# A change to a kernel

A Trainium2 kernel in Tile for eight cores. Each change is traced through the code before it is run; then its result is given, and at the end why.

## The inputs

From the reference program:

~~~python
D_MODEL = 1024
BATCH = 1
SEQ = 512
DEPTH = 1
CHUNK = 64
N_META = 16
HEAD_DIM = 64
N_HEADS = (D_MODEL // 2) // HEAD_DIM
N_KV_HEADS = 2
GQA_RATIO = N_HEADS // N_KV_HEADS
WINDOW = 128
WIN_CHUNKS = WINDOW // CHUNK
D_ATTN = N_HEADS * HEAD_DIM
D_KV = N_KV_HEADS * HEAD_DIM
POOL_WINDOWS = (2, 4, 8, 16)
N_POOL_GROUPS = len(POOL_WINDOWS)
D_POOL = D_MODEL // 2
POOL_GROUP_DIM = D_POOL // N_POOL_GROUPS
D_MIX = D_ATTN + D_POOL
D_IN = D_ATTN + 2 * D_KV + D_POOL
N_EXPERTS = 32
TOP_K = 4
D_EXPERT = D_MODEL
SWIGLU_LIMIT = 7.0
SWIGLU_ALPHA = 1.702
MOE_BLOCK = 256
EPS = 1e-5
NEG = -1e30
kernel_name = "hymba_swa_sink_pool_moe_streaming"
_drawn_inputs = setup_float32
def setup_float32(seed: int = 0) -> dict:
    key = jax.random.key(0)
    ks = jax.random.split(key, 20)
    f32 = jnp.float32
    nrm = lambda k, shape, s: (jax.random.normal(k, shape, f32) * s).astype(f32)
    return {
        "x": nrm(ks[0], (BATCH, SEQ, D_MODEL), 1.0),
        "meta_tokens": nrm(ks[1], (N_META, D_MODEL), 1.0),
        "norm_mix_g": 1.0 + nrm(ks[2], (DEPTH, D_MODEL), 0.02),
        "w_in": nrm(ks[3], (DEPTH, D_MODEL, D_IN), D_MODEL ** -0.5),
        "b_in": nrm(ks[4], (DEPTH, D_IN), 0.02),
        "attn_sinks": nrm(ks[5], (DEPTH, N_HEADS), 0.5),
        "w_pool": nrm(ks[6], (DEPTH, N_POOL_GROUPS, POOL_GROUP_DIM, POOL_GROUP_DIM), POOL_GROUP_DIM ** -0.5),
        "pool_scale": 1.0 + nrm(ks[7], (DEPTH, D_POOL), 0.02),
        "w_out": nrm(ks[8], (DEPTH, D_MIX, D_MODEL), D_MIX ** -0.5),
        "norm_ffn_g": 1.0 + nrm(ks[9], (DEPTH, D_MODEL), 0.02),
        "w_router": nrm(ks[10], (DEPTH, D_MODEL, N_EXPERTS), D_MODEL ** -0.5),
        "b_router": nrm(ks[11], (DEPTH, N_EXPERTS), 0.01),
        "w_gate": nrm(ks[12], (DEPTH, N_EXPERTS, D_MODEL, D_EXPERT), D_MODEL ** -0.5),
        "b_gate": nrm(ks[13], (DEPTH, N_EXPERTS, D_EXPERT), 0.02),
        "w_up": nrm(ks[14], (DEPTH, N_EXPERTS, D_MODEL, D_EXPERT), D_MODEL ** -0.5),
        "b_up": nrm(ks[15], (DEPTH, N_EXPERTS, D_EXPERT), 0.02),
        "w_down": nrm(ks[16], (DEPTH, N_EXPERTS, D_EXPERT, D_MODEL), D_EXPERT ** -0.5),
        "b_down": nrm(ks[17], (DEPTH, N_EXPERTS, D_MODEL), 0.02),
        "norm_final_g": 1.0 + nrm(ks[18], (D_MODEL,), 0.02),
    }
def setup_float32(seed=0):
    import zlib
    import numpy as np
    out = dict(_drawn_inputs(seed))
    spreads = {}
    factors = {'attn_sinks': 6.04, 'b_gate': 7.062, 'b_up': 8.0, 'b_down': 6.756, 'norm_final_g': 2.907}
    for name, (base, spread) in spreads.items():
        noise = np.random.default_rng([zlib.crc32(name.encode()), seed]).standard_normal(out[name].shape)
        drawn = base * np.exp(spread * noise) if base else spread * noise
        out[name] = __import__('jax').numpy.asarray(drawn.astype(out[name].dtype))
    for name, factor in factors.items():
        out[name] = (out[name] * factor).astype(out[name].dtype)
    return out
def setup_inputs():
    return {k: jnp.asarray(v).astype(jnp.bfloat16) for k, v in setup_float32(0).items()}
~~~

## The kernel

This version passes the check below.

~~~python
from concourse import mybir
import concourse.bass as bass
BF = mybir.dt.bfloat16
F32 = mybir.dt.float32
AF = mybir.ActivationFunctionType
OP = mybir.AluOpType
AX = mybir.AxisListType
GROUPS = [list(range(8))]
CAP = 96
NBX = (512 - 1) // CAP
NQ = 4
CH = 256
ENG = mybir.EngineType
NEG = -1.0e30
def input_shard_spec():
    e = ("core_a", "core_b", "hbm")
    s = {}
    for n in ("w_gate", "w_up", "w_down"):
        s[n] = (None, e, None, None)
    for n in ("b_gate", "b_up"):
        s[n] = (None, e, None)
    return s
def kernel(tc, ins, outs):
    nc = tc.nc
    V, S, G, PE = nc.vector, nc.scalar, nc.gpsimd, nc.tensor
    SYNC = mybir.DependencyInfo(mybir.DependencyClass.Sync, mybir.DependencyReason.DATA)
    x, meta = ins["x"], ins["meta_tokens"]
    w_in = ins["w_in"][0].rearrange("(k p) c -> p k c", p=128)
    w_out = ins["w_out"][0].rearrange("(k p) c -> p k c", p=128)
    from contextlib import ExitStack
    es = ExitStack()
    with es:
        cp = es.enter_context(tc.sbuf_pool(name="const", bufs=1))
        wp = es.enter_context(tc.sbuf_pool(name="wring", bufs=18))
        psp = es.enter_context(tc.psum_pool(name="ps", bufs=1))
        rot = [0]
        def ps(p, shape, dt=F32, b=None):
            if b is None:
                b = rot[0] % 8
                rot[0] += 1
            t = psp.tile([128, 512], F32, name="ps", tag=f"b{b}")
            n = 1
            for s_ in shape:
                n *= s_
            v = t[:] if dt == F32 else t[:].bitcast(dt)
            v = v[:p, :n]
            if len(shape) == 2:
                v = v.rearrange("p (a b) -> p a b", a=shape[0])
            elif len(shape) == 3:
                v = v.rearrange("p (a b c) -> p a b c", a=shape[0], b=shape[1])
            return v
        es.enter_context(tc.manual_schedule(engines={
            ENG.PE, ENG.DVE, ENG.Activation, ENG.Pool, ENG.SP}))
        fmsg = cp.tile([64, 1024], BF, name="fmsg")
        gates = cp.tile([64, 32], F32, name="gates")
        evf = cp.tile([128, 4, 1024], BF, name="evf")
        evg = cp.tile([128, 4, 32], F32, name="evg")
        y8 = [cp.tile([64, 8, CH], BF, name=f"y8_{c}") for c in range(4)]
        fin = cp.tile([64, 8, 2, 512], BF, name="fin")
        hres = cp.tile([64, 1024], F32, name="hres")
        gf = cp.tile([64, 1024], BF, name="gf")
        vc2 = cp.tile([128, 76], F32, name="vc2")
        ap_ = tc.sbuf_pool(name="attn", bufs=1)
        ap = ap_.__enter__()
        xo = ap.tile([64, 1024], BF, name="xo")
        xm = ap.tile([80, 1024], BF, name="xm")
        wkv = ap.tile([128, 8, 256], BF, name="wkv")
        wq = ap.tile([128, 8, 512], BF, name="wq")
        wpi = ap.tile([128, 8, 512], BF, name="wpi")
        wo = ap.tile([128, 8, 1024], BF, name="wo")
        vt1 = ap.tile([8, 128], BF, name="vt1")
        vt2 = ap.tile([76, 128], BF, name="vt2")
        brow = ap.tile([1, 768], BF, name="brow")
        mrow = ap.tile([2, 4, 145], BF, name="mrow")
        skt = ap.tile([2, 4], BF, name="skt")
        wpool = ap.tile([128, 4, 128], BF, name="wpool")
        wr = ap.tile([128, 8, 32], BF, name="wr")
        br = ap.tile([64, 32], BF, name="br")
        bd = ap.tile([32, 1024], BF, name="bd")
        stream = []
        def sload(out, in_, eng=None):
            d = (eng or nc.sync).dma_start(out=out, in_=in_)
            if len(stream) >= 4:
                tc.add_manual_dep(d.ins, stream[-4].ins.name, SYNC, reason="queue depth")
            stream.append(d)
            return d
        def sload2(out, in_):
            sload(out[:, 0:4, :], in_[:, 0:4, :])
            sload(out[:, 4:8, :], in_[:, 4:8, :])
        def rows(dst, src):
            nc.sync.dma_start(out=dst, in_=src.rearrange("(k p) -> k p", p=128))
        V.memset(mrow[:], 0.0)
        sload(wq[:, 0:4, 0:256], w_in[:, 0:4, 0:256], nc.scalar)
        sload(wq[:, 4:8, 0:256], w_in[:, 4:8, 0:256], nc.scalar)
        S.dma_start(out=vt1[:], in_=ins["norm_mix_g"][0].rearrange("(k p) -> k p", p=128))
        S.dma_start(out=brow[:], in_=ins["b_in"][:, 0:768])
        pid_s = nc.sync.partition_id()
        nc.sync.dma_start(out=xo[:], in_=x[0, bass.ds(pid_s * 64, 64), :])
        prev = nc.sync.snap(((pid_s + 7) % 8) * 64)
        nc.sync.dma_start(out=xm[16:80, :], in_=x[0, bass.ds(prev, 64), :])
        nc.sync.dma_start(out=xm[0:16, :], in_=meta[:, :])
        sload2(wkv[:], w_in[:, :, 512:768])
        nc.sync.dma_start(out=skt[:], in_=ins["attn_sinks"][0].rearrange("(j h) -> h j", h=2))
        sload2(wq[:, :, 256:512], w_in[:, :, 256:512])
        sload2(wpi[:, :, 0:256], w_in[:, :, 768:1024])
        nc.sync.dma_start(out=wpool[:], in_=ins["w_pool"][0].rearrange("g c e -> c g e"))
        rows(vt2[0:4, :], ins["pool_scale"][0])
        rows(vt2[4:12, :], ins["norm_ffn_g"][0])
        sload2(wpi[:, :, 256:512], w_in[:, :, 1024:1280])
        nc.sync.dma_start(out=vt2[12:44, :], in_=ins["b_gate"][0].rearrange("e (k p) -> (e k) p", p=128))
        nc.sync.dma_start(out=vt2[44:76, :], in_=ins["b_up"][0].rearrange("e (k p) -> (e k) p", p=128))
        sload2(wo[:, :, 0:256], w_out[:, :, 0:256])
        nc.sync.dma_start(out=wr[:], in_=ins["w_router"][0].rearrange("(k p) e -> p k e", p=128))
        sload2(wo[:, :, 256:512], w_out[:, :, 256:512])
        nc.sync.dma_start(out=br[:], in_=ins["b_router"][0:1, :].broadcast_to([64, 32]))
        sload2(wo[:, :, 512:768], w_out[:, :, 512:768])
        nc.sync.dma_start(out=bd[:], in_=ins["b_down"][0])
        sload2(wo[:, :, 768:1024], w_out[:, :, 768:1024])
        nc.sync.dma_start(out=gf[:], in_=ins["norm_final_g"][None, :].broadcast_to([64, 1024]))
        gu = {}
        dn = {}
        wgv = ins["w_gate"][0].rearrange("e (k p) f -> e p k f", p=128)
        wuv = ins["w_up"][0].rearrange("e (k p) f -> e p k f", p=128)
        wdv = ins["w_down"][0].rearrange("e (k p) f -> e p k f", p=128)
        def wtile(src):
            t = wp.tile([128, 8, 256], BF, name="wt", tag="wt")
            sload2(t, src)
            return t
        def load_gu(e, qs):
            for q in qs:
                gu[e, q, 0] = wtile(wgv[e][:, :, q * 256:(q + 1) * 256])
                gu[e, q, 1] = wtile(wuv[e][:, :, q * 256:(q + 1) * 256])
        def load_dn(e):
            for c in range(4):
                dn[c, e] = wtile(wdv[e][:, :, c * CH:(c + 1) * CH])
        load_gu(0, (0, 1, 2, 3))
        load_gu(1, (0,))
        load_dn(0)
        load_gu(1, (1, 2, 3))
        ones = cp.tile([128, 128], BF, name="ones")
        V.memset(ones[:], 1.0)
        ident = cp.tile([128, 128], BF, name="ident")
        G.affine_select(out=ident[:], in_=ones[:], compare_op=OP.is_equal, fill=0.0, base=0,
                        pattern=[[-1, 128]], channel_multiplier=1)
        mhalf = cp.tile([128, 2], F32, name="mhalf")
        V.memset(mhalf[:], -0.5)
        ss = ap.tile([128, 2], F32, name="ss")
        V.memset(ss[:], 1.0)
        ssa = ap.tile([64, 1], F32, name="ssa")
        ssb = ap.tile([80, 1], F32, name="ssb")
        qbd = ap.tile([128, 4, 128], BF, name="qbd")
        V.memset(qbd[:], 0.0)
        ind = ap.tile([2, 128], BF, name="ind")
        G.affine_select(out=ind[:], in_=ones[0:2, :], compare_op=OP.is_ge, fill=0.0, base=0,
                        pattern=[[1, 128]], channel_multiplier=-64)
        G.affine_select(out=ind[:], in_=ind[:], compare_op=OP.is_ge, fill=0.0, base=63,
                        pattern=[[-1, 128]], channel_multiplier=64)
        warm = cp.tile([128, 1], F32, name="warm")
        S.activation(warm[:], mhalf[:, 0:1], AF.Exp)
        upper = cp.tile([128, 128], BF, name="upper")
        G.affine_select(out=upper[:], in_=ones[:], compare_op=OP.is_gt, fill=0.0, base=0,
                        pattern=[[1, 128]], channel_multiplier=-1)
        iota = cp.tile([128, CAP], BF, name="iota")
        G.iota(iota[:], pattern=[[1, CAP]], base=1, channel_multiplier=0,
               allow_small_or_imprecise_dtypes=True)
        identf = cp.tile([128, 128], F32, name="identf")
        G.tensor_copy(identf[:], ident[:])
        mtab = ap.tile([128, 8], F32, name="mtab")
        V.memset(mtab[:], 1.0)
        V.memset(mtab[:, 0:1], 0.0)
        pid_v = nc.vector.partition_id()
        msel = ap.tile([128, 1], F32, name="msel")
        V.tensor_copy(msel[:], mtab[:, bass.ds(pid_v, 1)])
        mneg = ap.tile([128, 1], F32, name="mneg")
        V.tensor_scalar(mneg[:], msel[:], 1.0, -NEG, OP.subtract, OP.mult)
        for j in range(4):
            V.tensor_scalar(mrow[:, j, 80:144], ones[0:2, 0:64], mneg[0:2, :], None, OP.mult)
        cc = es.enter_context(tc.collective(
            replica_groups=GROUPS, sems=10,
            shared_outs=[evf[:], evg[:], fin[:]] + [t[:] for t in y8]))
        uT = ap.tile([128, 8, 144], BF, name="uT")
        def rstd_of(out, s_, n):
            V.tensor_scalar(out, s_, 1.0 / n, 1e-5, OP.mult, OP.add)
            G.tensor_tensor(out, out, mhalf[0:out.shape[0], 0:out.shape[1]], OP.pow)
        wps = ps(128, [128], b=0)
        def spin(n):
            for i in range(n):
                PE.matmul(wps, lhsT=ones[:], rhs=ones[:], start=(i == 0), stop=(i == n - 1))
        def spin_at(n, b):
            t = ps(128, [128], b=b)
            for i in range(n):
                PE.matmul(t, lhsT=ones[:], rhs=ones[:], start=(i == 0), stop=(i == n - 1))
        spin(36)
        gps1 = ps(128, [8], BF, b=1)
        PE.transpose(gps1, vt1[:], ident[0:8, 0:8])
        gmix = ap.tile([128, 8], F32, name="gmix")
        jka = ap.tile([64, 1024], BF, name="jka", tag="hTj")
        jkb = ap.tile([80, 1024], BF, name="jkb", tag="u80")
        S.activation(jka[:], xo[:], AF.Square, accum_out=ssa[:])
        V.scalar_tensor_tensor(jkb[:], xm[:], 1.0, xm[:], OP.mult, OP.mult, accum_out=ssb[:])
        V.tensor_scalar(ss[0:64, 0:1], ssa[:], 1.0 / 1024, 1e-5, OP.mult, OP.add)
        V.tensor_scalar(ss[0:80, 1:2], ssb[:], 1.0 / 1024, 1e-5, OP.mult, OP.add)
        G.tensor_tensor(ss[:], ss[:], mhalf[:], OP.pow)
        V.tensor_copy(gmix[:], gps1)
        brd = ap.tile([1, 2, 2, 64], BF, name="brd")
        V.tensor_copy(brd[:], brow[:, 512:640].rearrange("a (g d) -> a g d", g=2).unsqueeze(2).broadcast_to([1, 2, 2, 64]))
        G.tensor_copy(mrow[:, :, 144], skt[:])
        us = []
        for (xt, n, col) in ((xo, 64, 0), (xm, 80, 1)):
            u = ap.tile([128, 1024], BF, name="u", tag=f"u{n}")
            V.tensor_scalar(u[:n, :], xt[:n, :], ss[:n, col:col + 1], None, OP.mult)
            us.append(u)
        hT = ap.tile([128, 2, 4, 64], F32, name="hT", tag="hTj")
        hps = [ps(128, [4, 64], b=6 + i) for i in range(2)]
        for d in range(8):
            PE.matmul(hps[d // 4][:, d % 4, :], lhsT=xo[:, d * 128:(d + 1) * 128], rhs=ident[0:64, 0:64],
                      start=(d % 4 == 0), stop=False)
        qps = [ps(128, [2, 64], b=2 + i) for i in range(2)]
        kps = ps(128, [2, 144], b=4)
        vpa = ps(80, [2, 128], b=5)
        for t in range(4):
            PE.matmul(qps[t // 2][:, t % 2, :], lhsT=brow[:, t * 128:(t + 1) * 128], rhs=ones[0:1, 0:64],
                      start=(t % 2 == 0), stop=False)
        for i in range(2):
            PE.matmul(vpa[:, i, :], lhsT=ones[0:1, :80], rhs=brow[:, 640:768], start=(i == 0), stop=False)
        for g in range(2):
            PE.matmul(kps[:, g, :], lhsT=brd[:, g, :, :].rearrange("p a b -> p (a b)"),
                      rhs=ones[0:1, 0:1].broadcast_to([1, 144]), start=(g == 0), stop=False)
        spin(14)
        wkd = ap.tile([128, 8, 2, 2, 64], BF, name="wkd")
        for g in range(2):
            G.tensor_copy(wkd[:, :, g, :, :], wkv[:, :, g * 64:g * 64 + 64].unsqueeze(2).broadcast_to([128, 8, 2, 64]))
        for i, (u, n, off) in enumerate(((us[0], 64, 0), (us[1], 80, 64))):
            tp = ps(128, [8, n], BF, b=i)
            for k in range(8):
                PE.transpose(tp[:, k, :], u[:n, k * 128:(k + 1) * 128], ident[:n, :n])
            V.tensor_tensor(uT[:, :, off:off + n], tp, gmix[:].unsqueeze(2).broadcast_to([128, 8, n]), OP.mult)
        for t in range(4):
            for k in range(8):
                PE.matmul(qps[t // 2][:, t % 2, :], lhsT=wq[:, k, t * 128:(t + 1) * 128], rhs=uT[:, k, 0:64],
                          start=False, stop=(k == 7 and t % 2 == 1))
        for g in range(2):
            for k in range(8):
                PE.matmul(kps[:, g, :], lhsT=wkd[:, k, g, :, :].rearrange("p a b -> p (a b)"),
                          rhs=uT[:, k, :], start=False, stop=(k == 7 and g == 1))
        for h in range(2):
            sl = slice(h * 64, h * 64 + 64)
            V.tensor_scalar(qbd[sl, 0:2, sl], qps[0][sl], 0.125, None, OP.mult)
            S.activation(qbd[sl, 2:4, sl], qps[1][sl], AF.Copy, scale=0.125)
        kT = ap.tile([128, 2, 144], BF, name="kT")
        V.tensor_copy(kT[:], kps)
        sps = [ps(128, [2, 145], b=i) for i in range(2)]
        for jj in range(2):
            PE.matmul(sps[jj], lhsT=ind[:], rhs=mrow[:, jj * 2:jj * 2 + 2, :], start=True, stop=False)
        for j in range(4):
            PE.matmul(sps[j // 2][:, j % 2, 0:144], lhsT=qbd[:, j, :], rhs=kT[:, j // 2, :], start=False,
                      stop=(j % 2 == 1))
        nm = ap.tile([128, 4], F32, name="nm")
        den = ap.tile([128, 4], F32, name="den")
        pe_ = ap.tile([128, 4, 145], F32, name="pe_")
        pb = ap.tile([128, 4, 144], BF, name="pb")
        for jj in range(2):
            V.tensor_reduce(nm[:, jj * 2:jj * 2 + 2], sps[jj], AX.X, OP.max, negate=True)
        for j in range(4):
            S.activation(pe_[:, j, :], sps[j // 2][:, j % 2, :], AF.Exp, bias=nm[:, j:j + 1],
                         accum_out=den[:, j:j + 1])
        for i, (n, off) in enumerate(((64, 0), (80, 64))):
            for k in range(8):
                PE.matmul(vpa[0:n, i, :], lhsT=uT[:, k, off:off + n], rhs=wkv[:, k, 128:256], start=False,
                          stop=(k == 7 and i == 1))
        ppss = []
        for gg in range(2):
            pps = ps(128, [2, 144], b=2 + gg)
            for g2 in range(2):
                g = gg * 2 + g2
                for k in range(8):
                    PE.matmul(pps[:, g2, :], lhsT=wpi[:, k, g * 128:(g + 1) * 128], rhs=uT[:, k, :],
                              start=(k == 0 and g2 == 0), stop=(k == 7 and g2 == 1))
            ppss.append(pps)
        vo = ap.tile([64, 2, 2, 64], BF, name="vo")
        vm = ap.tile([80, 2, 2, 64], BF, name="vm")
        pw = ap.tile([128, 4, 80], F32, name="pw")
        pmeta = ap.tile([128, 4, 16], F32, name="pmeta")
        vps2 = ps(128, [76], BF, b=4)
        PE.transpose(vps2, vt2[:], ident[0:76, 0:76])
        tpa = ps(64, [4, 128], BF, b=0)
        tpb = ps(80, [4, 128], BF, b=1)
        def vcopy(eng, vt_, n, i):
            eng(vt_[:], vpa[0:n, i, :].rearrange("p (g d) -> p g d", g=2).unsqueeze(2).broadcast_to([n, 2, 2, 64]))
        vcopy(S.copy, vo, 64, 0)
        vcopy(S.copy, vm, 80, 1)
        for jj in range(2):
            V.reciprocal(den[:, jj * 2:jj * 2 + 2], den[:, jj * 2:jj * 2 + 2])
            for j in (jj * 2, jj * 2 + 1):
                V.tensor_scalar(pb[:, j, :], pe_[:, j, 0:144], den[:, j:j + 1], None, OP.mult)
        for gg in range(2):
            gs = slice(gg * 2, gg * 2 + 2)
            S.copy(pw[:, gs, 16:80], ppss[gg][:, :, 0:64])
            S.copy(pmeta[:, gs, :], ppss[gg][:, :, 64:80])
        def pool_fix(gg):
            gs = slice(gg * 2, gg * 2 + 2)
            V.tensor_tensor(pw[:, gs, 0:16], ppss[gg][:, :, 128:144], pmeta[:, gs, :], OP.subtract)
            V.scalar_tensor_tensor(pw[:, gs, 0:16], pw[:, gs, 0:16], msel[:], pmeta[:, gs, :], OP.mult, OP.add)
        pTa = ap.tile([64, 4, 128], BF, name="pTa")
        pTb = ap.tile([80, 4, 128], BF, name="pTb")
        for j in range(4):
            PE.transpose(tpa[:, j, :], pb[:, j, 0:64], ident[:])
        for j in range(4):
            PE.transpose(tpb[:, j, :], pb[:, j, 64:144], ident[:])
        pool_fix(0)
        V.tensor_copy(pTa[:], tpa)
        S.copy(pTb[:], tpb)
        mixT = ap.tile([128, 8, 64], BF, name="mixT")
        ops_ = [ps(128, [2, 128], b=(5, 0)[i]) for i in range(2)]
        for half, (vv, pT) in enumerate(((vo, pTa), (vm, pTb))):
            for j in range(4):
                g = j // 2
                PE.matmul(ops_[g][:, j % 2, :], lhsT=vv[:, g, :, :].rearrange("p a b -> p (a b)"), rhs=pT[:, j, :],
                          start=(half == 0 and j % 2 == 0), stop=(half == 1 and j % 2 == 1))
        S.copy(vc2[:], vps2)
        pscale = vc2[:, 0:4]
        gffn = vc2[:, 4:12]
        bg = vc2[:, 12:44]
        bu = vc2[:, 44:76]
        pool_fix(1)
        dT = ap.tile([128, 4, 64], BF, name="dT")
        src = pw
        for lvl in range(4):
            w = 2 << lvl
            st = w // 2
            dst = ap.tile([128, 4, 80], F32, name=f"sw{lvl}")
            V.tensor_tensor(dst[:, lvl:4, w - 1:80], src[:, lvl:4, w - 1:80], src[:, lvl:4, w - 1 - st:80 - st], OP.add)
            V.scalar_tensor_tensor(dT[:, lvl, :], dst[:, lvl, 16:80], 1.0 / w, pw[:, lvl, 16:80], OP.mult, OP.subtract)
            src = dst
            if lvl == 0:
                V.tensor_copy(mixT[0:64, 0:2, :], ops_[0][0:64, :, 0:64])
                V.tensor_copy(mixT[64:128, 0:2, :], ops_[0][64:128, :, 64:128])
        S.copy(mixT[0:64, 2:4, :], ops_[1][0:64, :, 0:64])
        S.copy(mixT[64:128, 2:4, :], ops_[1][64:128, :, 64:128])
        def out_proj(ds, ks):
            for d in ds:
                for k in ks:
                    PE.matmul(hps[d // 4][:, d % 4, :], lhsT=wo[:, k, d * 128:(d + 1) * 128], rhs=mixT[:, k, :],
                              start=False, stop=(k == 7 and d % 4 == 3))
        out_proj((0, 1, 2, 3), (0, 1, 2, 3))
        yps = ps(128, [4, 64], b=2)
        for g in range(4):
            PE.matmul(yps[:, g, :], lhsT=wpool[:, g, :], rhs=dT[:, g, :], start=True, stop=True)
        V.tensor_tensor(mixT[:, 4:8, :], yps, pscale.unsqueeze(2).broadcast_to([128, 4, 64]), OP.mult)
        out_proj((4, 5, 6, 7), (0, 1, 2, 3))
        out_proj(range(8), (4, 5, 6, 7))
        wrf = ap.tile([128, 8, 32], F32, name="wrf")
        G.tensor_copy(wrf[:], wr[:])
        sq = ap.tile([128, 2, 4, 64], BF, name="sq")
        hg = ap.tile([128, 2, 4, 64], F32, name="hg")
        hgb = ap.tile([128, 2, 4, 64], BF, name="hgb")
        gfb = lambda i: gffn[:, i * 4:i * 4 + 4].unsqueeze(2).broadcast_to([128, 4, 64])
        V.tensor_tensor(hg[:, 0], hps[0], gfb(0), OP.mult)
        S.activation(sq[:, 1], hps[1], AF.Square)
        S.activation(sq[:, 0], hps[0], AF.Square)
        V.tensor_tensor(hg[:, 1], hps[1], gfb(1), OP.mult)
        V.tensor_copy(hgb[:, 0], hg[:, 0])
        S.copy(hgb[:, 1], hg[:, 1])
        spin_at(6, 5)
        sps1 = ps(64, [8], b=3)
        rps = ps(64, [64], b=0)
        for k in (4, 5, 6, 7, 0, 1, 2, 3):
            PE.matmul(sps1[:, 0:1], lhsT=sq[:, k // 4, k % 4, :], rhs=ones[:, 0:1], start=(k == 4), stop=(k == 3))
        for k in range(8):
            PE.matmul(rps[:, 0:32], lhsT=hg[:, k // 4, k % 4, :], rhs=wrf[:, k, :], start=(k == 0), stop=(k == 7))
        rs = ap.tile([64, 1], F32, name="rs")
        rstd_of(rs[:], sps1[:, 0:1], 1024)
        ftp = [ps(64, [512], BF, b=b) for b in (1, 4)]
        for k in range(8):
            PE.transpose(ftp[k // 4][:, (k % 4) * 128:(k % 4 + 1) * 128], hgb[:, k // 4, k % 4, :], ident[:])
        spin_at(24, 5)
        lg = ap.tile([64, 32], F32, name="lg")
        V.scalar_tensor_tensor(lg[:], rps[:, 0:32], rs[:], br[:], OP.mult, OP.add)
        t8 = ap.tile([64, 8], F32, name="t8")
        V.max(t8[:], lg[:])
        ntop = ap.tile([64, 1], F32, name="ntop")
        V.tensor_scalar(ntop[:], t8[:, 0:1], -1.0, None, OP.mult)
        el = ap.tile([64, 32], F32, name="el")
        S.activation(fmsg[:, 0:512], ftp[0], AF.Copy, scale=rs[:])
        V.tensor_scalar(fmsg[:, 512:1024], ftp[1], rs[:], None, OP.mult)
        S.activation(el[:], lg[:], AF.Exp, bias=ntop[:])
        gden = ap.tile([64, 1], F32, name="gden")
        em = ap.tile([64, 32], F32, name="em")
        V.scalar_tensor_tensor(em[:], lg[:], t8[:, 3:4], el[:], OP.is_ge, OP.mult, accum_out=gden[:])
        V.reciprocal(gden[:], gden[:])
        V.tensor_scalar(gates[:], em[:], gden[:], None, OP.mult)
        inc0 = cc.remote_dma_broadcast_einops(evf[:], fmsg[:], remote_sem=cc.sems[0],
                                              repeat="R (j p) c -> S (R p) j c", sizes={"j": 4})
        inc7 = cc.remote_dma_broadcast_einops(evg[:], gates[:], remote_sem=cc.sems[7],
                                              repeat="R (j p) c -> S (R p) j c", sizes={"j": 4})
        cc.wait_inc(cc.sems[7], inc7, acquire=[evg[:]])
        cc.wait_inc(cc.sems[0], inc0, acquire=[evf[:]])
        V.tensor_copy(hT[:, 0], hps[0])
        S.copy(hT[:, 1], hps[1])
        gT = ap.tile([32, 64], BF, name="gT")
        gtp = ps(32, [64])
        PE.transpose(gtp, gates[:], identf[0:64, 0:64])
        V.tensor_copy(gT[:], gtp)
        for hh in range(2):
            rps2 = ps(64, [512])
            for k in range(4):
                PE.transpose(rps2[:, k * 128:(k + 1) * 128], hT[:, hh, k, :], identf[:])
            S.copy(hres[:, hh * 512:(hh + 1) * 512], rps2)
        for hh in range(2):
            bps = ps(64, [512])
            PE.matmul(bps, lhsT=gT[:], rhs=bd[:, hh * 512:(hh + 1) * 512], start=True, stop=True)
            V.tensor_tensor(hres[:, hh * 512:(hh + 1) * 512], bps, hres[:, hh * 512:(hh + 1) * 512], OP.add)
        load_gu(2, (0,))
        ap_.__exit__(None, None, None)
        mp_ = tc.sbuf_pool(name="moe", bufs=1, reuse_waits="tile")
        mp = es.enter_context(mp_)
        ep = es.enter_context(tc.sbuf_pool(name="act", bufs=2, reuse_waits="tile"))
        gm = mp.tile([128, 4, 4], F32, name="gm")
        V.tensor_copy(gm[:], evg[:, :, bass.ds(pid_v * 4, 4)])
        mk = mp.tile([128, 16], BF, name="mk")
        V.tensor_scalar(mk[:], gm[:].rearrange("p j e -> p (j e)"), 0.0, None, OP.is_gt)
        gmb = mp.tile([128, 16], BF, name="gmb")
        S.activation(gmb[:], gm[:].rearrange("p j e -> p (j e)"), AF.Copy, scale=0.5)
        spin_at(24, 5)
        pps2 = ps(128, [16])
        for j in range(4):
            for i in range(j):
                PE.matmul(pps2[:, j * 4:j * 4 + 4], lhsT=ones[:], rhs=mk[:, i * 4:i * 4 + 4], start=(i == 0), stop=False)
            PE.matmul(pps2[:, j * 4:j * 4 + 4], lhsT=upper[:], rhs=mk[:, j * 4:j * 4 + 4], start=(j == 0), stop=True)
        posp = mp.tile([128, 16], F32, name="posp")
        V.scalar_tensor_tensor(posp[:], pps2, 1.0, mk[:], OP.add, OP.mult)
        pm = mp.tile([128, 4, 4, CAP], BF, name="pm")
        def onehot(e):
            for j in range(4):
                V.tensor_scalar(pm[:, e, j, :], iota[:], posp[:, j * 4 + e:j * 4 + e + 1], None, OP.is_equal)
        hid = mp.tile([128, 4, 8, CAP], BF, name="hid")
        sT = mp.tile([CAP, 4, 512], BF, name="sT")
        gsl = mp.tile([CAP, 4], F32, name="gsl")
        xgs = {}
        def do_gather(xg, pme):
            for hh in range(2):
                gps = ps(128, [4, CAP])
                for k in range(4):
                    for j in range(4):
                        kk = hh * 4 + k
                        PE.matmul(gps[:, k, :], lhsT=evf[:, j, kk * 128:(kk + 1) * 128], rhs=pme[:, j, :],
                                  start=(j == 0), stop=(j == 3))
                if hh == 0:
                    S.copy(xg[:, 0:4, :], gps)
                else:
                    V.tensor_copy(xg[:, 4:8, :], gps)
        def gather(e):
            xgs[e] = ep.tile([128, 8, CAP], BF, name="xg", tag="xg")
            do_gather(xgs[e], pm[:, e])
        def do_gate_up(e, q, xg, wg, wu, hout):
            ups = [ps(128, [2, CAP]) for _ in range(2)]
            for m, w in enumerate((wg, wu)):
                for f in range(2):
                    for k in range(8):
                        PE.matmul(ups[m][:, f, :], lhsT=w[:, k, f * 128:(f + 1) * 128], rhs=xg[:, k, :],
                                  start=(k == 0), stop=(k == 7))
            g1 = ep.tile([128, 2, CAP], BF, name="g1", tag="g1")
            u1 = ep.tile([128, 2, CAP], BF, name="u1", tag="u1")
            th = ep.tile([128, 2, CAP], BF, name="th", tag="th")
            for f in range(2):
                b = e * 8 + q * 2 + f
                V.tensor_scalar(g1[:, f, :], ups[0][:, f, :], bg[:, b:b + 1], 7.0, OP.add, OP.min)
                S.activation(u1[:, f, :], ups[1][:, f, :], AF.Identity, bias=bu[:, b:b + 1])
            S.activation(th[:], g1[:], AF.Tanh, scale=0.851)
            V.tensor_scalar(u1[:], u1[:], 7.0, -7.0, OP.min, OP.max)
            V.scalar_tensor_tensor(g1[:], th[:], 1.0, g1[:], OP.add, OP.mult)
            V.scalar_tensor_tensor(hout, u1[:], 1.0, g1[:], OP.add, OP.mult)
        def gate_up(e, q):
            do_gate_up(e, q, xgs[e], gu[e, q, 0], gu[e, q, 1], hid[:, e, q * 2:q * 2 + 2, :])
        def do_slots(pme, e, sTv, gv):
            tps = ps(CAP, [512], BF)
            for j in range(4):
                PE.transpose(tps[:, j * 128:(j + 1) * 128], pme[:, j, :], ident[:])
            V.tensor_copy(sTv, tps)
            gsp = ps(CAP, [4])
            for j in range(4):
                PE.matmul(gsp[:, 0:1], lhsT=pme[:, j, :], rhs=gmb[:, j * 4 + e:j * 4 + e + 1],
                          start=(j == 0), stop=(j == 3))
            V.tensor_copy(gv, gsp[:, 0:1])
        def scatter_prep(e):
            do_slots(pm[:, e], e, sT[:, e, :], gsl[:, e:e + 1])
        zt = mp.tile([64, 1024], F32, name="zt")
        y_sb = [mp.tile([128, 4, CH], BF, name=f"y{c}") for c in range(4)]
        zs = mp.tile([64, 4], F32, name="zs")
        osb = mp.tile([CAP, 4, 4, CH], BF, name="osb")
        ypart = mp.tile([128, 4, 4, CH], BF, name="ypart")
        zg = mp.tile([64, 1024], F32, name="zg")
        yps_ = {}
        def down(e, c, b=None):
            ops2 = ps(CAP, [CH], b=b)
            for k in range(8):
                PE.matmul(ops2, lhsT=hid[:, e, k, :], rhs=dn[c, e][:, k, :], start=(k == 0), stop=(k == 7))
            S.activation(osb[:, c, e, :], ops2, AF.Copy, scale=gsl[:, e:e + 1])
        def scatter(yp, c, j2, e, start, stop):
            for j1 in range(2):
                j = j2 * 2 + j1
                PE.matmul(yp[:, j1, :], lhsT=sT[:, e, j * 128:(j + 1) * 128], rhs=osb[:, c, e, :],
                          start=(start and j1 == 0), stop=(stop and j1 == 1))
        def evac2(dst, c, pair):
            V.tensor_copy(dst[:, 0:2, :], pair[0])
            S.copy(dst[:, 2:4, :], pair[1])
        def partial(c, second):
            pair = [ps(128, [2, CH]) for _ in range(2)]
            for j2 in range(2):
                if second:
                    PE.matmul(pair[j2], lhsT=ident[:], rhs=ypart[:, c, j2 * 2:j2 * 2 + 2, :], start=True, stop=False)
                    scatter(pair[j2], c, j2, 2, False, True)
                else:
                    scatter(pair[j2], c, j2, 0, True, False)
                    scatter(pair[j2], c, j2, 1, False, True)
            evac2(ypart[:, c], c, pair)
        def combine_pre(c, bb):
            yps_[c] = [ps(128, [2, CH], b=b) for b in bb]
            for j2 in range(2):
                PE.matmul(yps_[c][j2], lhsT=ident[:], rhs=ypart[:, c, j2 * 2:j2 * 2 + 2, :], start=True, stop=False)
        def combine_post(c, bb=None):
            fresh = c not in yps_
            if fresh:
                yps_[c] = [ps(128, [2, CH], b=b) for b in bb]
            for j2 in range(2):
                scatter(yps_[c][j2], c, j2, 3, fresh, True)
            if fresh:
                for j2 in range(2):
                    V.tensor_tensor(y_sb[c][:, j2 * 2:j2 * 2 + 2, :], yps_[c][j2],
                                    ypart[:, c, j2 * 2:j2 * 2 + 2, :], OP.add)
            else:
                evac2(y_sb[c], c, yps_[c])
            inc = cc.remote_dma_broadcast_einops(y8[c][:], y_sb[c][:], remote_sem=cc.sems[1 + c],
                                                 rearrange="R (S p) j c -> S (j p) R c")
            cc.wait_inc(cc.sems[1 + c], inc, acquire=[y8[c][:]])
        def reduce_chunk(c, b, base):
            cs = slice(c * CH, (c + 1) * CH)
            zp = ps(64, [CH], b=b)
            for r in range(8):
                PE.matmul(zp, lhsT=ident[0:64, 0:64], rhs=y8[c][:, r, :], start=(r == 0), stop=(r == 7))
            V.tensor_tensor(zt[:, cs], zp, base[:, cs], OP.add)
            zj = ep.tile([64, CH], BF, name="zj", tag="zj")
            S.activation(zj[:], zt[:, cs], AF.Square, accum_out=zs[:, c:c + 1])
            V.tensor_tensor(zg[:, cs], zt[:, cs], gf[:, cs], OP.mult)
        nbi = mp.tile([1, 8], mybir.dt.int32, name="nbi")
        cnt = mp.tile([1, 8], F32, name="cnt")
        mk32 = mp.tile([128, 4, 32], BF, name="mk32")
        ovengs = [ENG.PE, ENG.DVE, ENG.Activation, ENG.Pool, ENG.SP]
        def ld(i, hi):
            return nc.values_load(nbi[0:1, i:i + 1], engines=ovengs, min_val=0, max_val=hi)
        def count_tokens():
            V.tensor_scalar(mk32[:], evg[:], 0.0, None, OP.is_gt)
            cps = ps(128, [64])
            for j in range(4):
                PE.matmul(cps[:, 0:32], lhsT=ones[:], rhs=mk32[:, j, :], start=(j == 0), stop=(j == 3))
            for j in range(4):
                PE.matmul(cps[:, 32:36], lhsT=ones[:], rhs=mk[:, j * 4:j * 4 + 4], start=(j == 0), stop=(j == 3))
            V.tensor_reduce(cnt[:, 4:5], cps[0:1, 0:32], AX.X, OP.max)
            V.tensor_copy(cnt[:, 0:4], cps[0:1, 32:36])
            V.tensor_copy(nbi[:, 0:5], cnt[:, 0:5])
        def extra_blocks():
            n_max = ld(4, 512)
            with tc.If(n_max > CAP):
                G.memset(ypart[:], 0.0)
                for e in range(4):
                    n = ld(e, 512)
                    V.tensor_copy(oposb[:], posp[:].rearrange("p (j e) -> p j e", e=4)[:, :, e])
                    for b in range(NBX):
                        with tc.If(n > CAP * (b + 1)):
                            one_block(e)
                incx = 0
                for c in range(4):
                    incx += cc.remote_dma_broadcast_einops(y8[c][:], ypart[:, c], remote_sem=cc.sems[8],
                                                           rearrange="R (S p) j c -> S (j p) R c")
                cc.wait_inc(cc.sems[8], incx, acquire=[t[:] for t in y8])
                for c in range(4):
                    reduce_chunk(c, c, zt)
                final_norm()
                incx = cc.remote_dma_broadcast_einops(evf[:], zo[:].rearrange("p h c -> p (h c)"), remote_sem=cc.sems[9],
                                                      repeat="R (j p) c -> S (R p) j c", sizes={"j": 4})
                cc.wait_inc(cc.sems[9], incx, acquire=[evf[:]])
                for r in range(8):
                    nc.sync.dma_start(out=outs[0][0, r * 64:(r + 1) * 64, :].rearrange("(j p) c -> p j c", j=4),
                                      in_=evf[r * 16:(r + 1) * 16])
        oposb = mp.tile([128, 4], F32, name="oposb")
        opm = mp.tile([128, 4, CAP], BF, name="opm")
        oxg = mp.tile([128, 8, CAP], BF, name="oxg")
        ohid = mp.tile([128, 8, CAP], BF, name="ohid")
        osT = mp.tile([CAP, 512], BF, name="osT")
        ogs = mp.tile([CAP, 1], F32, name="ogs")
        oo = mp.tile([CAP, CH], BF, name="oo")
        ow = [mp.tile([128, 8, 256], BF, name=f"ow{i}") for i in range(2)]
        def one_block(e):
            V.tensor_scalar(oposb[:], oposb[:], float(-CAP), None, OP.add)
            for j in range(4):
                V.tensor_scalar(opm[:, j, :], iota[:], oposb[:, j:j + 1], None, OP.is_equal)
            do_gather(oxg, opm)
            do_slots(opm, e, osT[:], ogs[:])
            for q in range(NQ):
                cq = slice(q * 256, (q + 1) * 256)
                G.dma_start(out=ow[0][:], in_=wgv[e][:, :, cq])
                G.dma_start(out=ow[1][:], in_=wuv[e][:, :, cq])
                do_gate_up(e, q, oxg, ow[0], ow[1], ohid[:, q * 2:q * 2 + 2, :])
            for c in range(4):
                w = ow[c % 2]
                G.dma_start(out=w[:], in_=wdv[e][:, :, c * CH:(c + 1) * CH])
                op2 = ps(CAP, [CH])
                for k in range(8):
                    PE.matmul(op2, lhsT=ohid[:, k, :], rhs=w[:, k, :], start=(k == 0), stop=(k == 7))
                S.activation(oo[:], op2, AF.Copy, scale=ogs[:])
                for j2 in range(2):
                    yp = ps(128, [2, CH])
                    for j1 in range(2):
                        j = j2 * 2 + j1
                        PE.matmul(yp[:, j1, :], lhsT=osT[:, j * 128:(j + 1) * 128], rhs=oo[:],
                                  start=(j1 == 0), stop=(j1 == 1))
                    yv = ypart[:, c, j2 * 2:j2 * 2 + 2, :]
                    V.tensor_tensor(yv, yp, yv, OP.add)
        onehot(0)
        gather(0)
        for e in range(1, 4):
            onehot(e)
        gate_up(0, 0)
        for e in range(4):
            for q in range(1, NQ):
                gate_up(e, q)
                if q == 1:
                    scatter_prep(e)
                    if e < 3:
                        gather(e + 1)
                if e == 2:
                    partial(q - 1, False)
                if e == 3 and q < 3:
                    partial(q + 1, True)
            if e < 3:
                gate_up(e + 1, 0)
                if e == 2:
                    partial(3, False)
            if e == 1:
                count_tokens()
            if e == 0:
                load_dn(1)
                load_gu(2, (1, 2, 3))
                load_gu(3, (0,))
            if e < 3:
                for c in range(4):
                    down(e, c)
                    if e == 2 and c > 1:
                        partial(c - 2, True)
            if e == 1:
                load_dn(2)
                load_gu(3, (1, 2, 3))
                load_dn(3)
        combine_pre(0, (4, 5))
        combine_pre(3, (6, 7))
        down(3, 0, 0)
        down(3, 1, 1)
        combine_post(0)
        down(3, 2, 0)
        combine_post(1, (2, 3))
        combine_pre(2, (4, 5))
        down(3, 3, 1)
        combine_post(2)
        combine_post(3)
        for c in range(4):
            reduce_chunk(c, c, hres)
        zr = mp.tile([64, 1], F32, name="zr")
        zo = mp.tile([64, 2, 512], BF, name="zo")
        ov_ = outs[0][0].rearrange("(r p) (h c) -> p r h c", r=8, h=2)
        def final_norm():
            V.tensor_reduce(zr[:], zs[:], AX.X, OP.add)
            rstd_of(zr[:], zr[:], 1024)
            V.tensor_scalar(zo[:, 0, :], zg[:, 0:512], zr[:], None, OP.mult)
            S.activation(zo[:, 1, :], zg[:, 512:1024], AF.Copy, scale=zr[:])
        final_norm()
        incs = [cc.remote_dma_broadcast_einops(fin[:, :, hh, :], zo[:, hh, :], remote_sem=cc.sems[5 + hh],
                                               repeat="R p c -> S p R c") for hh in range(2)]
        for hh in range(2):
            cc.wait_inc(cc.sems[5 + hh], incs[hh], acquire=[fin[:, :, hh, :]])
            nc.sync.dma_start(out=ov_[:, :, hh, :], in_=fin[:, :, hh, :])
        extra_blocks()
~~~

## The check

Each version is built for the chip and then run in the instruction-level simulator with its race detector on. The run must end, and the outputs must be finite and agree with the reference within bounds. A version can fail by a data race, a semaphore race, a deadlock, NaN or inf, wrong values, a read of memory that it has not written, or a refusal by the build. The simulator fills memory that was never written with NaN and refuses most reads of bytes that still belong to an earlier tile. Tile gives a tile its slot at its first write; tiles of one tag take their slots in the order in which the code first writes them, while other ready work may be reordered; a deadlock over slots is found when the kernel is built. The race detector takes semaphore waits and drains, with what follows from them, as order. Queue order serves between TensorE's matmuls and transposes, except in the row-tile case below; on another engine it does not order a compute instruction's write after an earlier compute instruction's read, whatever the distance. It also counts as data races, when nothing orders them, two engines on one PSUM bank and 32-partition quadrant, reads included; two matmuls from different row tiles of one tiling mode into one bank and quadrant; and two Pool instructions in which different Q7 cores both read or both write the same 16 partitions, the cores being counted from each operand's start partition. A wait on an engine's compute instruction covers its earlier compute instructions. Most reads of SBUF or PSUM bytes last written under another tensor's name are refused, padding included.

## Change 1, to the kernel above

~~~diff
--- before.py
+++ after.py
@@ -6,7 +6,7 @@
 OP = mybir.AluOpType
 AX = mybir.AxisListType
 GROUPS = [list(range(8))]
-CAP = 96
+CAP = 64
 NBX = (512 - 1) // CAP
 NQ = 4
 CH = 256
~~~

### Trace

1. The diff has one hunk. `CAP` goes 96 to 64, and with it `NBX = (512 - 1) // CAP` goes 5 to 7. Touched shapes: `iota`, `pm`, `hid`, `sT`, `gsl`, `xg`, `g1`/`u1`/`th`, `osb`, `opm`, `oxg`, `ohid`, `osT`, `ogs`, `oo`. Touched PSUM views: `[4, CAP]`, `[2, CAP]` and partition counts `CAP`. Touched conditions: `n_max > CAP`, `n > CAP * (b + 1)`, and the shift `float(-CAP)`.

2. Space and banks. Every changed tile shrinks or stays, so SBUF falls. `gps` is 4*64 fp32 = 1024 B and `ups` 512 B, each inside a 2 KiB bank. `tps` is 64 partitions by 512 bf16 = 1 KiB. Nothing exceeds a bank.

3. Operands. `scatter` now has K=64: `lhsT=sT[:, e, ...]` and `rhs=osb[:, c, e, :]` both have partitions 0..63. Could this raise the row-tile conflict? Every such operand starts at partition 0, and the 128-row `ident` matmul before it in `partial` uses another tiling mode; no second 64-row tile starts at 64. Outputs of `down` and `do_slots` start at partition 0 with M=64. Closed.

4. Accumulation. In `scatter`, `start and j1 == 0` clears the bank; j1=1 finds clear bits and overwrites its own columns. The Trainium skill's PSUM page states this per bank and quadrant; M stays 128 here, so all four quadrants are covered.

5. Does the first pass lose tokens? `iota` is 1..64 and `posp` is slot+1, or 0 for an unrouted token. Ranks 65 and up match nothing in `onehot`, so they must come from `extra_blocks`. There are 512*4 = 2048 assignments over 32 experts, mean 64. Unless every expert gets exactly 64, `n_max` exceeds 64, so the branch is practically certain to run. Its correctness decides.

6. The branch is uniform: `cnt[:, 4:5]` is the maximum over all 32 columns of `evg`, identical on every core, so all cores enter the exchanges. `nbi[:, 0:5]` is written before loads of columns 0..4.

7. Blocks by hand. For count 80, b=0: 80 > 64 runs; `oposb` becomes posp-64, so ranks 65..80 match 1..16; unrouted entries are -64. b=1: 80 > 128 is false. For count 130, b=0 and b=1 run, the second with posp-128 = 1, 2. Last, b=6 needs n > 448 and covers ranks 449..512. Seven extra blocks plus the first cover 512.

8. Block contents. `do_gather` writes all of `oxg`; four `q` trips write all eight `ohid` planes; `do_slots` writes `osT` and `ogs`; `ow` is filled before each use. Could `ypart` be stale? `G.memset(ypart[:], 0.0)` comes first, and ordinary partials were already consumed. One block rotates 2+2+8+4*3 = 24 banks, so rotation is unchanged modulo 8. Unused slots have zero one-hot columns and finite biases, hence gate weight 0.

9. Second reduction. The four `ypart` sends add to `incx` on `cc.sems[8]`, waited once; `sems[9]` is also used once, and `sems=10` covers both. `reduce_chunk(c, c, zt)` adds the correction to the existing `zt`, then rewrites `zs` and `zg`; `final_norm` normalizes the full sum. The mapping `R (S p) j c -> S (j p) R c` is that of the first exchange.

10. Can a peer overwrite `y8` while another core still reads it? Each core's `fin` send needs `zo`, which needs all four `zs` columns and thus its `y8` reads. The branch follows the waits on `cc.sems[5 + hh]`, which need every core's send. Which engine executes those waits, and the order `cc` adds, is not printed; this leaves a residual risk. `evf` closes more firmly: its second send uses `zo` made after the `sems[8]` wait, so every peer has sent its finished `ypart` after its gathers.

11. Output. The second store sends row `r*64 + j*16 + p` from partition `r*16+p`, plane j, which inverts the `repeat` pattern. It overwrites the first `fin` stores on the same DRAM rows; queue order is insufficient, so Tile's access tracking must supply the wait, and no printed line bypasses it.

12. Numerics. The overflow is summed into bf16 `ypart` with few adds, then into fp32 `zt`. This is about the rounding of the usual `ypart` path.

13. No definite fault emerges. The riskiest new execution is the second write of `y8`; the preceding `cc.wait_inc(cc.sems[5 + hh], ...)` is what closes it. The forecast is a pass by way of the overflow path, with a race in its exchange or double output store as the main alternative.

Verdict before the run: it passes the check (chance of passing: 77 in 100).

### Result

The version failed with a data race.

~~~text
concourse.bass_interp.WorkerRaceCondition: Worker process crashed during simulation: 1 (exit code 1), 2 (exit code 1), 3 (exit code 1), 4 (exit code 1), 5 (exit code 1), 6 (exit code 1), 7 (exit code 1), 8 (exit code 1)
Worker 1 raised bass_rust.RaceCondition: Multi-core race on y8_0_109: prior op issued by core 0, current op issued by core 1 (detected on core 0)
WRITE(y8_0_109) without proper synchronization with prior op READ(y8_0_109) which is core 0 PE instruction #2497, but this WRITE is only synchronized with core 0 PE instructions through #2493.
Prior Instruction I-2161 :  PE Matmult out=[dt.float32@ps_2159_set:[[512, 64], [1, 256]]] in=[dt.bfloat16@y8_0_109_set+256:[[2048, 64], [1, 256]], dt.bfloat16@ident_233_set:[[128, 64], [1, 64]]] start_tensor_calc=False stop_tensor_calc=False tile_size=(64, 64) tile_position=(0, 0) ldweights=False  layer=timed_kernel
Current Instruction I-11204 :  PL RemoteDMABroadcastHostgenTriggerAnt out=[dt.bfloat16@y8_0_109_set:[[2048, 64], [1, 2048]]] in=[dt.bfloat16@ypart_828_set:[[4096, 128], [1, 1024]]] contiguous_bytes=512 remote_sem=109 remote_sem_name=collective_8_88 local_sem_update=SyncUpdate(sync_type='semaphore', id=124, ant_name='DMAHOSTGEN1_88', update_mode='sem-add-imm', update_value=16, update_reg=None) src_stride_d=4194304 src_stride_i=262144 src_stride_j=512 dst_stride_s=512 dst_stride_i=262144 dst_stride_j=4194304 dim_i=16 dim_j=4 dst_shared=False cce=0 cce_dtype=0 replica_group_size=8 port_peer_only= [cut]
Prior Instruction Traceback:
File "kernel.py", line 666, in kernel
reduce_chunk(c, c, hres)
File "kernel.py", line 540, in reduce_chunk
PE.matmul(zp, lhsT=ident[0:64, 0:64], rhs=y8[c][:, r, :], start=(r == 0), stop=(r == 7))
Current Instruction Traceback:
File "kernel.py", line 681,
~~~

## Trying a fix

Core 1's Pool broadcast of ypart overwrites core 0's y8_0 without being ordered after core 0's PE instruction #2497, which reads it; core 1 is ordered with core 0's PE only through #2493. Offset +256 is r=1 in reduce_chunk(0, 0, hres). With CAP = 64, n_max exceeds CAP and the overflow exchange runs. Step 10 trusts cc.wait_inc on cc.sems[5 + hh], but that holds later accesses to fin, here SP's stores; nothing makes Pool's later sends wait. A peer's fin send does prove its y8 reads finished, since zo needs all four zs columns. The repair can carry that arrival to Pool. Making this wait block the collective does so before any overflow send and reuses an unconditional exchange. The evf rewrite needs no such change: its zo depends on every peer's ypart on cc.sems[8].

~~~diff
--- before.py
+++ after.py
@@ -677,5 +677,5 @@
                                                repeat="R p c -> S p R c") for hh in range(2)]
         for hh in range(2):
-            cc.wait_inc(cc.sems[5 + hh], incs[hh], acquire=[fin[:, :, hh, :]])
+            cc.wait_inc(cc.sems[5 + hh], incs[hh], acquire=[fin[:, :, hh, :]], block_collective=True)
             nc.sync.dma_start(out=ov_[:, :, hh, :], in_=fin[:, :, hh, :])
         extra_blocks()
~~~

Pool now waits for all eight cores' fin arrivals before sending ypart, so every peer's four reduce_chunk reads precede the second write of y8. Both fin sends are issued before either wait and on every core, so no cycle of waits forms; counts and space stay the same. The first race may have hidden a fault later in the overflow path, such as in the evf exchange or the second output store. Their printed dependences look complete, so a pass is likelier. Chance of passing: 80 in 100.

The patched version passed the check.

The run confirms that a Pool wait for all eight cores' `fin` sends orders the second write of `y8`, and that the overflow path then gives correct values; it was not run on a chip. This cures the fault. Either half's wait alone would likely do, since each `zo` half uses `zr`, but that was not tested. Pool now also waits at this point when the arm is skipped; a wait inside the arm would likely avoid that.

## Why change 1 failed

The deciding rule, settled from the tools' source, is that `cc.wait_inc` on one of `cc.sems` executes nothing by default: this core's later accesses to the acquired buffers wait, and here Pool's later sends touch none of them. With `block_collective=True` it runs as a Pool wait and holds the collective's later sends.

At `CAP = 96` these lines were likely protected because no expert's count exceeded 96 and the arm was skipped. On a chip no harm is shown by the code or message; the check objects because nothing orders the pair.

The trace in hindsight. Step 10 asked the right question and then failed. It took "The branch follows the waits on `cc.sems[5 + hh]`, which need every core's send" as order for Pool, while admitting that the executing engine was unknown. Listing the later users of `fin` would have shown only `nc.sync.dma_start(out=ov_[:, :, hh, :], in_=fin[:, :, hh, :])`, on SP. Step 13 repeated that false closure as the line that settles the riskiest write.

Step 5 was right that the arm would run, and the arithmetic of steps 2, 7 and 8 recounts correctly. Step 11's worry about the double output store is no second fault on this evidence: those lines stay unchanged in the patched version, which passed.

To carry over. When a constant makes a skipped arm run, and that arm pushes again into a buffer that peers read, find an instruction, on the sending engine or among those the send's data depends on, that waits for a signal sent after those peers' reads; a default `cc.wait_inc` alone holds no engine.
